# A change to a kernel

A Trainium2 kernel in Tile. Each change is traced through the code before it is run; then its result is given, and at the end why.

## The inputs

From the reference program:

~~~python
D_MODEL = 1024
BATCH = 1
SEQ = 1024
DEPTH = 1
GRID_W = 64
CTX_LEN = 256
ATT_HEADS = 16
ATT_KV_HEADS = 4
ATT_HEAD_DIM = 64
ATT_GROUP = ATT_HEADS // ATT_KV_HEADS
WINDOW = 128
ATT_BLOCK = 128
ROPE_BASE = 10000.0
ATT_SCALE = ATT_HEAD_DIM ** -0.5
ML_HEADS = 4
ML_QK_DIM = 128
ML_V_DIM = 256
ML_CHUNK = 128
D_FF = 2816
CONV_W = 3
EPS = 1e-6
NEG_INF = -1e30
ATT_Q_W = ATT_HEADS * ATT_HEAD_DIM
ATT_KV_W = ATT_KV_HEADS * ATT_HEAD_DIM
ML_QK_W = ML_HEADS * ML_QK_DIM
ML_V_W = ML_HEADS * ML_V_DIM
ML_GATE_W = 2 * 2 * ML_HEADS
IN_SPLITS = (ATT_Q_W, ATT_KV_W, ATT_KV_W, ML_QK_W, ML_QK_W, ML_V_W, ML_V_W, ML_GATE_W, D_MODEL, D_MODEL)
IN_W = ATT_Q_W + 2 * ATT_KV_W + 2 * ML_QK_W + 2 * ML_V_W + ML_GATE_W + 2 * D_MODEL
kernel_name = "hybrid_mlstm_swa_dit_layer"
_drawn_inputs = setup_inputs
def setup_inputs(seed: int = 0) -> dict:
    key = jax.random.key(seed)
    ks = jax.random.split(key, 24)
    f32 = jnp.float32
    def nrm(k, shape, scale):
        return jax.random.normal(k, shape, f32) * scale
    gate_offset = jnp.array([0.0, 3.0], f32).reshape(1, 1, 2, 1)
    return {
        "x": nrm(ks[0], (BATCH, SEQ, D_MODEL), 1.0),
        "c": nrm(ks[1], (BATCH, D_MODEL), 1.0),
        "ctx": nrm(ks[2], (BATCH, CTX_LEN, D_MODEL), 1.0),
        "c_ctx": nrm(ks[3], (D_MODEL,), 1.0),
        "w_mod": nrm(ks[4], (DEPTH, D_MODEL, 6 * D_MODEL), 0.5 * D_MODEL ** -0.5),
        "b_mod": nrm(ks[5], (DEPTH, 6 * D_MODEL), 0.02),
        "norm1_w": 1.0 + nrm(ks[6], (DEPTH, D_MODEL), 0.02),
        "w_in": nrm(ks[7], (DEPTH, D_MODEL, IN_W), D_MODEL ** -0.5),
        "q_norm_w": 1.0 + nrm(ks[8], (DEPTH, ATT_HEAD_DIM), 0.02),
        "k_norm_w": 1.0 + nrm(ks[9], (DEPTH, ATT_HEAD_DIM), 0.02),
        "attn_sink": nrm(ks[10], (DEPTH, ATT_HEADS), 0.5),
        "ml_gate_b": gate_offset + nrm(ks[11], (DEPTH, 2, 2, ML_HEADS), 0.3),
        "ml_norm_w": 1.0 + nrm(ks[12], (DEPTH, ML_V_W), 0.02),
        "w_branch_att": nrm(ks[13], (DEPTH, ATT_Q_W, D_MODEL), ATT_Q_W ** -0.5),
        "w_branch_ml": nrm(ks[14], (DEPTH, ML_V_W, D_MODEL), ML_V_W ** -0.5),
        "w_out": nrm(ks[15], (DEPTH, D_MODEL, D_MODEL), D_MODEL ** -0.5),
        "norm2_w": 1.0 + nrm(ks[16], (DEPTH, D_MODEL), 0.02),
        "w_up": nrm(ks[17], (DEPTH, D_MODEL, 2 * D_FF), D_MODEL ** -0.5),
        "conv_w": nrm(ks[18], (DEPTH, CONV_W, 2 * D_FF), CONV_W ** -0.5),
        "conv_b": nrm(ks[19], (DEPTH, 2 * D_FF), 0.02),
        "w_down": nrm(ks[20], (DEPTH, D_FF, D_MODEL), D_FF ** -0.5),
    }
def setup_inputs(seed=0):
    import zlib
    import numpy as np
    out = dict(_drawn_inputs(seed))
    spreads = {}
    factors = {'ctx': 4.151,
     'b_mod': 2.872,
     'norm1_w': 8.0,
     'q_norm_w': 8.0,
     'k_norm_w': 8.0,
     'attn_sink': 8.0,
     'ml_norm_w': 33.067,
     'norm2_w': 8.0,
     'conv_b': 8.0}
    for name, (base, spread) in spreads.items():
        noise = np.random.default_rng([zlib.crc32(name.encode()), seed]).standard_normal(out[name].shape)
        drawn = base * np.exp(spread * noise) if base else spread * noise
        out[name] = jnp.asarray(drawn.astype(out[name].dtype))
    for name, factor in factors.items():
        out[name] = (out[name] * factor).astype(out[name].dtype)
    return out
~~~

## The kernel

This version passes the check below. Parts that the changes do not touch are left out, as marked.

~~~python
import math
from contextlib import ExitStack, nullcontext
import concourse.bass as bass
import concourse.tile as tile
from concourse import mybir
from concourse._compat import with_exitstack
F32 = mybir.dt.float32
F32R = mybir.dt.float32r
AF = mybir.ActivationFunctionType
ALU = mybir.AluOpType
AX = mybir.AxisListType
PSUM = bass.MemoryType.PSUM
# ... lines 13 to 16 left out
NCTX = 256
# ... lines 18 to 20 left out
NCB = NCTX // P
NBLK = NT // P
HD = 64
# ... lines 24 to 41 left out
class Weights:
# ... lines 43 to 50 left out
    def pair(self, src, n, block=None):
# ... lines 52 to 59 left out
        h, lo = self.halves(i, n)
# ... lines 61 to 63 left out
    def halves(self, i, n):
        h = self.hp.tile([P, 2, self.W], F32R, tag="h", name=f"{self.name}h{i}")[:, :, :n]
        lo = self.lp.tile([P, 2, self.W], F32R, tag="l", name=f"{self.name}l{i}")[:, :, :n]
        return h, lo
# ... lines 68 to 85 left out
def layer_kernel(ctx: ExitStack, tc: tile.TileContext, A: dict, out: bass.AP, dbg=None):
# ... lines 87 to 124 left out
    kx_d = dr.tile([NCB, P, MLH * DQK], F32, name="kx_d")
    vx_d = dr.tile([NCB, P, MLH * DV], F32, name="vx_d")
# ... lines 127 to 133 left out
    with ExitStack() as st:
        at = attention_setup(E, st)
        stage_startup(E, at)
# ... lines 137 to 140 left out
        if dbg.get("stop") != "hT":
            stage_attention(E, st, at)
# ... lines 143 to 201 left out
def attention_setup(E, st):
    nc, tc, A = E.nc, E.tc, E.A
    ap = st.enter_context(tc.tile_pool(name="at1", bufs=1, reuse_waits="tile"))
    at = Ctx()
# ... lines 206 to 233 left out
    Vc = ap.tile([P, NCB, NKV, P], F32R, name="Vc")
    at.__dict__.update(maskA=maskA, mask7=mask7, nsink=nsink, sink=sink, qw=qw, TA=TA, TB=TB, KcA=KcA, KcB=KcB, Vc=Vc, constants=constants, tables=tables)
    return at
def stage_startup(E, at):
# ... lines 238 to 240 left out
    with ExitStack() as st:
# ... lines 242 to 258 left out
        def load(i):
            t = block(f"x{i}")
            src = A["ctx"][i * P : (i + 1) * P] if i < NCB else A["x"][(i - NCB) * P : (i - NCB + 1) * P]
            nc.sync.dma_start(t, src)
            return t
        def norm(i, t, late=None):
            junk = wp.tile([P, D], F32, tag="junk", name=f"xj{i}", bufs=1)
            with ExitStack() as pin:
                if late is not None:
                    pin.enter_context(tc.issue_after(late.ins))
                if i >= NCB + 3:
# ... lines 270 to 300 left out
        def turn_context(k2):
            pt = tp_tile(f"xct{k2}")
            for j in range(2):
                for c in range(NCB):
# ... lines 305 to 313 left out
        for i in range(2):
# ... lines 315 to 323 left out
            if i == 0:
                modulation(0)
                for c in range(NCB):
# ... lines 327 to 329 left out
        at.constants()
# ... lines 331 to 347 left out
        def both(ps, w, n, ks):
            for k in ks:
                for c in range(NCB):
# ... lines 351 to 360 left out
        def latents(n):
            for _ in range(min(n, len(pieces))):
                t, k = pieces.pop(0)
                if k == 0:
                    for c in range(4):
                        norm(NCB + 4 * t + c, X[4 * t + c], wts.last if t == 0 and c >= 2 else None)
                latent(t, k)
        pkc = [mm_tile(f"pkc{c}") for c in range(NCB)]
        both(pkc, wkc, 256, range(0, KT, 2))
        kc = [wp.tile([P, 256], F32, tag="kc", name=f"kc{c}", bufs=2) for c in range(NCB)]
        for c in range(NCB):
# ... lines 372 to 374 left out
        for c in range(4):
            X[c] = load(NCB + c)
        ps2 = s_tile("pvc")
        pvc = [ps2[:, c * 512 : (c + 1) * 512] for c in range(NCB)]
        both(pvc, wvc, 256, range(0, KT, 2))
        def context_values(prior):
            for c in range(NCB):
                pv = pvc[c][:, :256].rearrange("p (h d) -> p h d", d=HD)
                with tc.issue_after(prior[0].ins):
                    copy_act(nc, at.Vc[:, c, :, 0:HD], pv)
                with tc.issue_after(prior[1].ins):
                    nc.vector.tensor_tensor(at.Vc[:, c, :, HD:P], pv, at.Vc[:, c, :, 0:HD].bitcast(F32), op=ALU.subtract)
        def context_keys():
            for c in range(NCB):
# ... lines 389 to 401 left out
                nc.vector.tensor_tensor(kv4, kv4, at.qw[:, 1, None, :].to_broadcast([P, NKV, HD]), op=ALU.mult)
                kk, kl = k_stack(kf, NKV, f"c{c}")
                for src, dst in ((kk, at.KcA), (kl, at.KcB)):
# ... lines 405 to 409 left out
        for i in range(4):
            if i % 2:
                ps2 = s_tile(f"cx{i}")
                pcx = [ps2[:, c * 512 : (c + 1) * 512] for c in range(NCB)]
            else:
                pcx = [mm_tile(f"cx{i}_{c}") for c in range(NCB)]
            w = []
            for k in range(0, KT, 2):
# ... lines 418 to 425 left out
                if i == 1 and k < 4:
                    for c in range(2 * k, 2 * k + 4, 2):
                        X[4 + c // 2] = load(NCB + 4 + c // 2)
            if i == 2:
                at.tables(cs)
            if i == 0:
                context_keys()
            for c in range(NCB):
# ... lines 434 to 445 left out
def stage_attention(E, st, at):
    nc, tc, A, ident, expo, hT, wts, vecT = E.nc, E.tc, E.A, E.ident, E.expo, E.hT, E.wts, E.vecT
    mm_tile, tp_tile, s_tile, attT_d = E.mm_tile, E.tp_tile, E.s_tile, E.attT_d
    maskA, mask7, nsink, sink, TA, TB = at.maskA, at.mask7, at.nsink, at.sink, at.TA, at.TB
    KcA, KcB, Vc = at.KcA, at.KcB, at.Vc
# ... lines 451 to 457 left out
    def proj(g, b):
# ... lines 459 to 469 left out
        if g == 0:
            nc.vector.tensor_tensor(E.gtile[:, NCB + b], ps[:, 384:400], E.gb, op=ALU.add)
# ... lines 472 to 495 left out
    def stacks(g, b):
# ... lines 497 to 507 left out
        halves = slice(0, HD), slice(HD, P)
        for r in range(2):
            hi, lo = halves[r], halves[1 - r]
# ... lines 511 to 513 left out
        for r in range(2):
            hi, lo = halves[r], halves[1 - r]
# ... lines 516 to 555 left out
    def pv(g, b):
        n = f"{g}_{b}"
        Ps, b0, b1 = S3.pop((g, b))
        nk = b1 - b0 + NCB
        po = mm_tile(f"po{n}")
        parts = []
        def values(kb, prior=None):
            ph, plo = parts[kb]
# ... lines 564 to 567 left out
        for kb in range(nk):
# ... lines 569 to 574 left out
            parts.append((ph, plo))
# ... lines 576 to 632 left out
    done = 0
    mod_load(E, dp, 0)
    for n in range(N + 5):
        if n % 2 and done < 48:
            mod_product(E, dp, done, 48)
            done += 1
        if n < N:
            proj(*seq[n])
        if 0 <= n - 1 < N:
            stacks(*seq[n - 1])
        if n not in SKIPS and n < N + len(SKIPS):
            filler(n - sum(s < n for s in SKIPS))
        if 0 <= n - 3 < N:
            scores(*seq[n - 3])
        if 0 <= n - 4 < N:
            pv(*seq[n - 4])
        filled()
        if done < 48:
            mod_product(E, dp, done, 48)
            done += 1
def stage_mlstm(E, st):
    nc, tc, A, ident, expo, hT, wts, dr = E.nc, E.tc, E.A, E.ident, E.expo, E.hT, E.wts, E.dr
    mm_tile, tp_tile, s_tile, mlT_d, gtile = E.mm_tile, E.tp_tile, E.s_tile, E.mlT_d, E.gtile
    E.psx_s.close()
    psd = E.psx_s.enter_context(tc.tile_pool(name="ps_d", bufs=2, space=PSUM, reuse_waits="tile"))
    E.d_tile = lambda name: psd.tile([P, 512], F32, tag="d", name=name)
    mp = st.enter_context(tc.tile_pool(name="ml1", bufs=1, reuse_waits="tile"))
    kp = st.enter_context(tc.tile_pool(name="mlk", bufs=13, reuse_waits="tile"))
    vp = st.enter_context(tc.tile_pool(name="mlv", bufs=13, reuse_waits="tile"))
    mlw = mp.tile([P, 2 * MLH], F32, name="mlw")
    nc.sync.dma_start(mlw, A["ml_norm_w"])
    mlmask = mp.tile([P, 2, P], F32, name="mlmask")
    nc.sync.dma_start(mlmask, A["mlmask"])
    ones2 = mp.tile([P, 4], F32, name="ones2")
    nc.gpsimd.memset(ones2, 0.0)
    nc.gpsimd.memset(ones2[:, 0:1], 1.0)
    zz = mp.tile([P, P], F32, name="zz")
    nc.gpsimd.memset(zz, 0.0)
    ones = mp.tile([P, P], F32, name="onesm")
    nc.gpsimd.memset(ones, 1.0)
    def b512(name):
        return bp.tile([P, 512], F32R, tag="b512", name=name)
    H = {}
    def orders(h):
        f = list(range(NBLK))
        bk = [1, 0] + list(range(NBLK - 1, NCB - 1, -1))
        return [(0, f), (1, bk)] if h % 2 == 0 else [(1, bk), (0, f)]
    def v_tiles(h, j, src):
        vh = vp.tile([P, DVA], F32R, tag="VH", name=f"VH{h}_{j}")
        vl = vp.tile([P, DVA], F32R, tag="VL", name=f"VL{h}_{j}")
        nc.gpsimd.tensor_copy(vh[:, DV:DVA], ones2[:, 0:2])
        nc.gpsimd.tensor_copy(vl[:, DV:DVA], ones2[:, 2:4])
        split_from(nc, vh[:, 0:DV], vl[:, 0:DV], src)
        return vh, vl
    def load_kv(h):
        src, w = A["w_ml"][h], []
        for k2 in range(KT // 2):
            if h == 0 or k2 < KT // 2 - 1:
                hi, lo = wts.pair(src[:, 2 * k2 : 2 * k2 + 2, :], 384)
            else:
                hi, lo = wts.halves(f"kv{h}", 384)
                for j in range(2):
                    raw = bp.tile([P, 512], F32, tag="b512", name=f"wr{h}_{j}")[:, :384]
                    nc.sync.dma_start(raw, src[:, 2 * k2 + j, :])
                    E.wkv = split_from(nc, hi[:, j], lo[:, j], raw, both=True)
            w += [(hi[:, j], lo[:, j]) for j in range(2)]
        H.setdefault(h, {})["wkv"] = w
    def proj_kv(h):
        w = H[h].pop("wkv")
        ks, vs = [None] * NBLK, [None] * NBLK
        for j in orders(h)[0][1]:
            k = kp.tile([P, DQK], F32, tag="k", name=f"k{h}_{j}")
            if j < NCB:
                nc.sync.dma_start(k, E.kx_d[j][:, h * DQK : (h + 1) * DQK])
                vr = kp.tile([P, DV], F32, tag="vr", name=f"vr{h}_{j}", bufs=2)
                nc.sync.dma_start(vr, E.vx_d[j][:, h * DV : (h + 1) * DV])
                vs[j] = v_tiles(h, j, vr)
            else:
                ps = mm_tile(f"kv{h}_{j}")
                mm3(nc, ps[:, :384], hT, w, sl((j - NCB) * P, P), sl(0, 384))
# ... lines 713 to 718 stand in the diff
                branch_sums()
        H.setdefault(h, {}).update(k=ks, V=vs)
    def proj_q(h):
        w = wts.load(A["w_mlqo"][h], 384)
        H.setdefault(h, {})["wqo"] = w
        qT = []
        for t in range(2):
            ps = mm_tile(f"q{h}_{t}")
            mm3(nc, ps, w, hT, sl(0, DQK), sl(t * 512, 512))
            qh, ql = b512(f"qh{h}_{t}"), b512(f"ql{h}_{t}")
            split_from(nc, qh, ql, ps)
            qT.append((qh, ql))
        H[h]["qT"] = qT
    def trans_k(h):
        kT = []
        for t in range(2):
            pt = tp_tile(f"kT{h}_{t}")
            for c in range(4):
                nc.tensor.transpose(pt[:, c * P : (c + 1) * P], H[h]["k"][NCB + 4 * t + c], ident)
            kh, kl = b512(f"kh{h}_{t}"), b512(f"kl{h}_{t}")
            split_from(nc, kh, kl, pt)
            kT.append((kh, kl))
        H[h]["kT"] = kT
    def halves(h):
        return (1, 0) if h % 2 == 0 else (0, 1)
    def proj_o(h):
        w = H[h]["wqo"]
        sgs = [rp.tile([P, 2, 512], F32, tag="sg", name=f"sg{h}_{t}", bufs=2) for t in range(2)]
        for t in halves(h):
            for v in range(2):
                ps = mm_tile(f"mo{h}_{t}_{v}")
                mm3(nc, ps, w, hT, sl(DQK + v * P, P), sl(t * 512, 512))
                fn = AF.Sigmoid if h == MLH - 1 else AF.Copy
                nc.scalar.activation(sgs[t][:, v], ps, fn)
        H[h]["sg"] = sgs
    GC = {}
    def gate_math():
        with ExitStack() as s2:
            gp = s2.enter_context(tc.tile_pool(name="gt", bufs=1, reuse_waits="tile"))
            def t128(name):
                return gp.tile([P, P], F32, name=name)
            lf = gp.tile([P, NBLK, 8], F32, name="lf")
            gv = gtile.rearrange("p j (d f h) -> p j d f h", d=2, f=2)
            fin = gp.tile([P, NBLK, 8], F32, name="fin")
            nc.vector.tensor_copy(fin.rearrange("p j (d h) -> p j d h", d=2), gv[:, :, :, 1])
            e = gp.tile([P, NBLK, 8], F32, name="ge")
            nc.scalar.activation(e, fin, AF.Abs)
            nc.scalar.activation(e, e, AF.Exp, scale=-1.0)
            u1 = gp.tile([P, NBLK, 8], F32, name="gu")
            nc.vector.tensor_scalar(u1, e, 1.0, None, op0=ALU.add)
            nc.scalar.activation(lf, u1, AF.Ln)
            r1 = gp.tile([P, NBLK, 8], F32, name="gr")
            nc.vector.tensor_scalar(r1, u1, -1.0, None, op0=ALU.add)
            nc.vector.tensor_tensor(e, e, r1, op=ALU.subtract)
            nc.vector.reciprocal(r1, u1)
            nc.vector.tensor_tensor(e, e, r1, op=ALU.mult)
            nc.vector.tensor_tensor(lf, lf, e, op=ALU.add)
            nc.vector.scalar_tensor_tensor(lf, fin, 0.0, lf, op0=ALU.min, op1=ALU.subtract)
            Ic, Fc = t128("Ic"), t128("Fc")
            nc.gpsimd.memset(Ic, 0.0)
            nc.gpsimd.memset(Fc, 0.0)
            row = gp.tile([1, 2 * P], F32, name="grow_s")
            nc.gpsimd.memset(row[:, 0:P], NEG)
            nc.gpsimd.memset(row[:, P : 2 * P], 0.0)
            def place(dst, src_of):
                d4 = dst.rearrange("p (d x) -> p d x", d=2)
                f3 = d4[:, 0, 0:40].rearrange("p (h j) -> p h j", h=4)
                b3 = d4[:, 1, 0:40].rearrange("p (h j) -> p h j", h=4)
                nc.vector.tensor_copy(f3, src_of(0, 0, NBLK))
                nc.vector.tensor_copy(b3[:, :, 1::-1], src_of(1, 0, NCB))
                nc.vector.tensor_copy(b3[:, :, NBLK - 1 : NCB - 1 : -1], src_of(1, NCB, NBLK))
            place(Ic, lambda d, a, z: gv[:, a:z, d, 0].rearrange("p j h -> p h j"))
            lf4 = lf.rearrange("p j (d h) -> p j d h", d=2)
            place(Fc, lambda d, a, z: lf4[:, a:z, d].rearrange("p j h -> p h j"))
            def to_rows(src, name):
                pt = tp_tile(f"gT{name}")
                nc.tensor.transpose(pt[:, :P], src, ident)
                o = t128(name)
                nc.vector.tensor_copy(o[0:64], pt[0:64, :P])
                nc.vector.tensor_copy(o[64:128], pt[64:128, P - 1 :: -1] if False else pt[64:128, 0:P][:, ::-1])
# ... lines 799 to 851 left out
    def rowidx(d, h, c):
        if d == 0:
            j = c
        else:
            j = (NCB - 1 - c) if c < NCB else NCB + (NBLK - 1 - c)
        return d * 64 + h * NBLK + j
    DM = {}
    def masked(h):
        for i in range(2):
            for d, _ in orders(h):
                t = i ^ d
                u = DM[h, t, d] = wp.tile([P, 4, P], F32, tag="ub", name=f"ub{h}_{t}_{d}", bufs=4)
                r0 = d * 64 + h * NBLK + NCB + 4 * (t if d == 0 else 1 - t)
# ... lines 865 to 871 left out
    def decays(h, pin):
        with pin:
            for i in range(2):
                for d, _ in orders(h):
                    t = i ^ d
                    r0 = d * 64 + h * NBLK + NCB + 4 * (t if d == 0 else 1 - t)
# ... lines 878 to 881 left out
    def states(h):
# ... lines 883 to 885 left out
        def update(d, i, c):
# ... lines 887 to 892 left out
            nc.vector.scalar_tensor_tensor(kl, ks[c], wk, kh.bitcast(F32), op0=ALU.mult, op1=ALU.subtract)
            pd = psd.tile([P, 512], F32, tag="d", name=f"dC{nm}")
            mm3(nc, pd[:, :DVA], [(kh, kl)], [VA[c]], sl(0, P), sl(0, DVA))
            if i == 0:
                Cs[d] = wp.tile([P, DVA], F32, tag=f"C{d}", name=f"C{nm}", bufs=1)
                nc.vector.tensor_copy(Cs[d], pd[:, :DVA])
            else:
                nc.vector.scalar_tensor_tensor(
                    Cs[d], Cs[d], GC["dec"][:, r : r + 1], pd[:, :DVA], op0=ALU.mult, op1=ALU.add
                )
            if i >= NCB - 1:
                ch = wp.tile([P, DVA], F32R, tag=f"CH{d}", name=f"CH{nm}", bufs=3)
                cl = wp.tile([P, DVA], F32R, tag=f"CL{d}", name=f"CL{nm}", bufs=3)
                split_from(nc, ch, cl, Cs[d])
                CHL[d][i + 1] = (ch, cl)
        for i in range(EARLY):
            for d, order in orders(h):
                update(d, i, order[i])
        H[h].update(update=update, CHL=CHL)
    def core(h):
        hd = H[h]
        col = GC["col"]
        qT, kT = hd["qT"], hd["kT"]
        VA, CHL, update = hd["V"], hd["CHL"], hd["update"]
        SD = [[None, None], [None, None]]
        pS = []
        for t in range(2):
            pS.append(mm_tile(f"S{h}_{t}"))
            for c in range(4):
                mm3(nc, pS[t][:, c * P : (c + 1) * P], [kT[t]], [qT[t]], sl(c * P, P), sl(c * P, P))
        for t, d in [(i ^ d, d) for i in range(2) for d, _ in orders(h)]:
            Dm = DM.pop((h, t, d))
            nc.vector.tensor_tensor(Dm, pS[t].rearrange("p (c t) -> p c t", c=4)[:, :: (1, -1)[d]], Dm, op=ALU.mult)
            sh, slo = b512(f"sh{h}_{t}_{d}"), b512(f"sl{h}_{t}_{d}")
            split_from(nc, sh, slo, Dm.rearrange("p c t -> p (c t)"))
            SD[d][t] = (sh, slo)
        hf = rp.tile([P, NB, DV], F32, tag="hf", name=f"hf{h}", bufs=1)
        def output(d, i, c, first):
            r = rowidx(d, h, c)
            nm = f"{h}_{d}_{i}"
            cc = c - NCB
            t, o = cc // 4, (cc % 4) * P
            ps = tp_tile(f"o{nm}")
            mm3(nc, ps[:, :DVA], [SD[d][t]], [VA[c]], sl(o if d == 0 else 3 * P - o, P), sl(0, DVA))
            pi = (E.fl_tile if (i + d) % 2 else tp_tile)(f"i{nm}")
            mm3(nc, pi[:, :DVA], [qT[t]], [CHL[d].pop(i)], sl(o, P), sl(0, DVA))
            num = wp.tile([P, 260], F32, tag="num", name=f"nm{nm}", bufs=3)
            nc.scalar.activation(num[:, :257], pi[:, :257], AF.Copy, scale=col("wI", r))
            nc.vector.tensor_tensor(num[:, :257], num[:, :257], ps[:, :257], op=ALU.add)
            nq = num[:, 256:257]
            nc.vector.scalar_tensor_tensor(num[:, 257:258], nq, -1.0, col("em", r), op0=ALU.mult, op1=ALU.max)
            nc.vector.tensor_tensor(num[:, 257:258], num[:, 257:258], nq, op=ALU.max)
            nc.vector.reciprocal(num[:, 258:259], num[:, 257:258])
            if first:
                nc.gpsimd.tensor_scalar(hf[:, cc], num[:, :DV], num[:, 258:259], 1.0, op0=ALU.mult, op1=ALU.mult)
            else:
                nc.vector.scalar_tensor_tensor(
                    hf[:, cc], num[:, :DV], num[:, 258:259], hf[:, cc], op0=ALU.mult, op1=ALU.add
                )
        seen = set()
        for i in range(NBLK):
            if EARLY <= i < NBLK - 1:
                for d, order in orders(h):
                    update(d, i, order[i])
            if i >= NCB:
                for d, order in orders(h):
                    output(d, i, order[i], order[i] not in seen)
                    seen.add(order[i])
        hd["hf"] = hf
    def readout(h):
        hf, sgs = H[h]["hf"], H[h]["sg"]
        for t in halves(h):
            if h < MLH - 1:
                nc.scalar.activation(sgs[t], sgs[t], AF.Sigmoid)
            rr = rp.tile([P, 8], F32, tag="rr", name=f"rr{h}_{t}", bufs=2)
            for c in range(4):
                junk = rp.tile([P, 512], F32, tag="mo", name=f"rj{h}_{t}_{c}", bufs=2)
                nc.scalar.activation(junk[:, :DV], hf[:, 4 * t + c], AF.Square, accum_out=rr[:, c : c + 1])
            nc.gpsimd.tensor_scalar(rr[:, 0:4], rr[:, 0:4], 1.0 / DV, EPS, op0=ALU.mult, op1=ALU.add)
            nc.gpsimd.tensor_tensor(rr[:, 4:8], rr[:, 0:4], expo[:, 0:4], op=ALU.pow)
# ... lines 973 to 981 stand in the diff
                    nc.tensor.transpose(pt[:, c * P : (c + 1) * P], hf[:, 4 * t + c, v * P : (v + 1) * P], ident)
                o = rp.tile([P, 512], F32, tag="mo", name=f"mo{h}_{t}_{v}", bufs=2)
                nc.vector.scalar_tensor_tensor(o, pt, mlw[:, 2 * h + v : 2 * h + v + 1], sgs[t][:, v], op0=ALU.mult, op1=ALU.mult)
                nc.sync.dma_start(mlT_d[h * DV + v * P : h * DV + (v + 1) * P, t * 512 : (t + 1) * 512], o)
    E.sums_d = {n: dr.tile([P, 4, KT // 2, 512], F32, name=f"{n}_d") for n in ("s_ba", "t_at", "s_bm")}
    SUMS = [(n, i) for n in ("s_ba", "t_at", "s_bm") for i in range(KT // 2)]
    def branch_sums():
        n, i = SUMS.pop(0)
        two = [rp.tile([P, 4, DV], F32, tag="sg", name=f"{n}{i}_{j}", bufs=2) for j in range(2)]
        x, y, z, w = [t.rearrange("p c d -> p (c d)")[:, o : o + 512] for t in two for o in (0, 512)]
        tt = nc.vector.tensor_tensor
        if n[0] == "s":
            wb = A["w" + n[1:]]
            for o, src in ((x, wb[0, :, i]), (y, wb[1, :, i]), (z, wb[1, :, i + 4]), (w, wb[0, :, i + 4])):
                nc.scalar.dma_start(o, src)
            tt(z, y, z, op=ALU.add)
            tt(y, x, y, op=ALU.subtract)
            tt(x, z, x, op=ALU.subtract)
            tt(w, w, x, op=ALU.subtract)
            res = z, x, y, w
        else:
            for o, r, t in ((x, i, 0), (y, i, 1), (w, i + 4, 0), (z, i + 4, 1)):
                nc.scalar.dma_start(o, E.attT_d[r * P : (r + 1) * P, t * 512 : (t + 1) * 512])
            tt(x, y, x, op=ALU.subtract)
            tt(y, z, y, op=ALU.subtract)
            tt(z, z, x, op=ALU.subtract)
            tt(w, w, z, op=ALU.subtract)
            res = x, z, y, w
        for j, o in enumerate(res):
            nc.sync.dma_start(E.sums_d[n][:, j, i], o)
    gate_math()
    bp = st.enter_context(tc.tile_pool(name="mlb", bufs=15, reuse_waits="tile"))
    wp = st.enter_context(tc.tile_pool(name="mlw", bufs=2, reuse_waits="tile"))
    rp = st.enter_context(tc.tile_pool(name="mlr", bufs=2, reuse_waits="tile"))
    load_kv(0)
    proj_kv(0)
    trans_k(0)
    states(0)
    proj_q(0)
    masked(0)
    decays(0, nullcontext())
    for h in range(MLH):
        core(h)
        proj_o(h)
        readout(h)
        if h + 1 < MLH:
            load_kv(h + 1)
        if h + 1 < MLH:
# ... lines 1030 to 1036 stand in the diff
            turn(h)
        if h + 1 < MLH:
            proj_q(h + 1)
            for _ in range((3, 4, 3)[h]):
                branch_sums()
def stage_tail(E, st):
    nc, tc, A, ident, expo, vecT, dr, out, dbg = E.nc, E.tc, E.A, E.ident, E.expo, E.vecT, E.dr, E.out, E.dbg
    attT_d, mlT_d, sga_d, sgm_d = E.attT_d, E.mlT_d, E.sga_d, E.sgm_d
    mm_tile, tp_tile, s_tile = E.mm_tile, E.tp_tile, E.s_tile
    V_N2, V_BM, V_CB, V_CW = 24, 32, 80, 124
    tp1 = st.enter_context(tc.tile_pool(name="tl1", bufs=1, reuse_waits="tile"))
    sX, sA = ExitStack(), ExitStack()
    left = lambda name, bufs: sX.enter_context(tc.tile_pool(name=name, bufs=bufs, reuse_waits="tile"))
    xts = [left(f"xt{i}", 8) for i in range(6)]
    rawp, op4p, op2p = left("ffr", 2), left("ffo", 10), left("ffq", 4)
    xts.append(left("xt6", 8))
    nx = [0]
    def op4(name, dt=F32R):
        return op4p.tile([P, 1024], dt, tag="o4", name=name)
    def op2(name, dt=F32R):
        return op2p.tile([P, 512], dt, tag="o2", name=name)
    def load_raw(src, nm, ks=range(2)):
        raws = {}
        for k4 in ks:
            raws[k4] = raw = rawp.tile([P, 4, 512], F32, tag="raw", name=f"{nm}r{k4}")
            for k2 in range(2):
                E.lastw = nc.sync.dma_start(raw[:, 2 * k2 : 2 * k2 + 2], src[:, 4 * k4 + 2 * k2 : 4 * k4 + 2 * k2 + 2, :])
        return raws
    def load_w(src, nm, gate=None, ks=range(2), raws=None):
        out = []
        for k4 in ks:
            raw = (raws or load_raw(src, nm, [k4]))[k4]
            for k2 in range(2):
                if gate is not None:
                    two = raw[:, 2 * k2 : 2 * k2 + 2]
                    nc.vector.tensor_tensor(two, two, gate[:, None, :].to_broadcast([P, 2, 512]), op=ALU.mult)
                h, lo = op4(f"{nm}h{k4}_{k2}"), op4(f"{nm}l{k4}_{k2}")
                E.wh = split_from(nc, h, lo, raw[:, 2 * k2 : 2 * k2 + 2].rearrange("p k c -> p (k c)"))
                for j in range(2):
                    out.append((h[:, j * 512 : (j + 1) * 512], lo[:, j * 512 : (j + 1) * 512]))
        return out
    xm_d = dr.tile([L, D], F32, name="xm_d")
    y1_d = dr.tile([D, L], F32, name="y1_d")
    sM = ExitStack()
    mp = sM.enter_context(tc.tile_pool(name="tlm", bufs=1, reuse_waits="tile"))
    gp = sM.enter_context(tc.tile_pool(name="tlg", bufs=1, reuse_waits="tile"))
    def x512(name, dt=F32R, pool=None):
        if pool is None:
            pool = nx[0] % 56 // 8
            nx[0] += 1
        return xts[pool].tile([P, 512], dt, tag="x", name=name)
    g1b = tp1.tile([P, D], F32, name="g1b")
    g2b = tp1.tile([P, D], F32, name="g2b")
    m2 = E.m2[:, 1:3]
    tiles = [(n, t, c) for n in range(2) for t in range(2) for c in range(4)]
    def place(n, t, c):
        r0 = n * 512 + c * P
        return slice(r0, r0 + P), slice(t * 512, (t + 1) * 512)
    def ahead(pool, src, tag, nm, bufs, order):
        got, todo = {}, list(order)
        def take(*which):
            while todo and (which not in got or len(got) < bufs - 4):
                j = todo.pop(0)
                got[j] = pool.tile([P, 512], F32, tag=tag, name=f"{nm}{j[0]}{j[1]}{j[2]}", bufs=bufs)
                rs, ts = place(*j)
                nc.scalar.dma_start(got[j], src[rs, ts])
            return got.pop(which, None)
        return take
    t0, t1 = slice(0, 512), slice(512, 1024)
    tt = nc.vector.tensor_tensor
    def factors(src, wb, T, S):
        rows = lambda k, t: lambda k0: src[(k + k0) * P : (k + k0 + 2) * P, t].rearrange("(k p) t -> p k t", p=P)
        cols8 = lambda n, k: lambda k0: wb[n][:, k + k0 : k + k0 + 2]
        sums = lambda s, i: lambda k0: s[:, i, k0 : k0 + 2]
        return [
            (rows(0, t0), cols8(0, 0)), (rows(4, t0), cols8(0, 4)), (sums(T, 1), sums(S, 1)), (sums(T, 0), sums(S, 0)),
            (sums(T, 2), sums(S, 2)), (rows(4, t1), sums(S, 3)), (sums(T, 3), cols8(1, 4)),
        ]
    sd = E.sums_d
    FACT = {
# ... lines 1117 to 1165 left out
        got, before = {}, y1
# ... lines 1167 to 1696 left out
def host_arrays(inp):
# ... lines 1698 to 1729 left out
    def halves(w):
        return np.stack([pk(w[:, :512]), pk(w[:, 512:])])
    a["w_ba"], a["w_bm"], a["w_o"] = halves(f["w_branch_att"][0]), halves(f["w_branch_ml"][0]), halves(f["w_out"][0])
# ... lines 1733 to 1736 left out
    a["w_dn"] = halves(f["w_down"][0])
# ... lines 1738 to 1770 left out
~~~

## The check

Each version is built for the chip and then run in the instruction-level simulator with its race detector on. The run must end, and the outputs must be finite and agree with the reference within bounds. A version can fail by a data race, a semaphore race, a deadlock, NaN or inf, wrong values, a read of memory that it has not written, or a refusal by the build. The simulator fills memory that was never written with NaN and refuses most reads of bytes that still belong to an earlier tile. Tile gives a tile its slot at its first write; tiles of one tag take their slots in the order in which the code first writes them, while other ready work may be reordered; a deadlock over slots is found when the kernel is built.

## Change 1, to the kernel above

~~~diff
--- before.py
+++ after.py
@@ -713,6 +713,9 @@
                 kc = copy_act(nc, k, ps[:, 0:DQK], scale=DQK ** -0.5)
                 vs[j] = v_tiles(h, j, ps[:, 128:384])
             ks[j] = k
+            if h and j >= NCB:
+                at = (2, 4)
+                turn(h - 1, [i for i in range(2) if at[i] == len(vs) - vs.count(None)])
             if h and j == orders(h)[0][1][5]:
                 decays(h, tc.issue_after(kc.ins))
             if h == 0 and j - NCB in (0, 3):
@@ -973,9 +976,9 @@
             for c in range(4):
                 x = hf[:, 4 * t + c]
                 E.turned = nc.vector.tensor_scalar(x, x, rr[:, 4 + c : 5 + c], None, op0=ALU.mult)
-    def turn(h):
+    def turn(h, parts=(0, 1)):
         hf, sgs = H[h]["hf"], H[h]["sg"]
-        for t in halves(h):
+        for t in [halves(h)[i] for i in parts]:
             for v in range(2):
                 pt = tp_tile(f"mt{h}_{t}_{v}")
                 for c in range(4):
@@ -1030,7 +1033,6 @@
             masked(h + 1)
         if h + 1 < MLH:
             proj_kv(h + 1)
-            turn(h)
             trans_k(h + 1)
             states(h + 1)
         if h == MLH - 1:
~~~

### Trace

1. The hunks, in order.
 - Hunk 1, in `proj_kv`: after `ks[j] = k`, for `h` above 0 and `j >= NCB`, calls `turn(h - 1, ...)` with a list picked by `at = (2, 4)`. It touches tp_tile PSUM, tag "mo" (2 slots), `hf`, `sg` and `mlT_d`.
 - Hunk 2: `turn` gains `parts`, indexing `halves(h)`.
 - Hunk 3: removes `turn(h)` between `proj_kv(h + 1)` and `trans_k(h + 1)`.

2. Hunk 2 by value. `halves(0)` is (1, 0), so parts [0] gives t=1 and parts [1] gives t=0. The default `(0, 1)` gives both halves in the former order. Under `if h == MLH - 1:` the call `turn(h)` remains, so head 3 writes all its rows. An empty list makes the loop run no trips, which is legal Python. The new `at` is local to `proj_kv` and replaces no other printed name that function uses.

3. Does `len(vs) - vs.count(None)` reach 2 and 4 inside the guard? `vs = [None] * NBLK`. NBLK is 10: two context blocks (NCTX = 256, P = 128) and eight latent blocks from SEQ 1024. Each trip sets one `vs[j]`, in either branch, before `ks[j] = k`. The count after trip m (from 1) is therefore m.

4. Run for h=1: `orders(1)` puts `bk` first, which is [1, 0, 9, 8, 7, 6, 5, 4, 3, 2].
 - Trip 1: j=1, count 1; `j >= NCB` is false.
 - Trip 2: j=0, count 2; `j >= NCB` is false, so no call is made, although 2 equals `at[0]`.
 - Trip 3: j=9, count 3; the list is empty and `turn(0, [])` writes nothing.
 - Trip 4: j=8, count 4; the list is [1], and `turn(0, [1])` handles t=0.
 - Trips 5 to 10: counts 5 to 10; the lists are empty.
 So part 0 of head 0, the t=1 half, is never turned.

5. Does an even head behave otherwise? For h=2 the order is 0, 1, 2, ..., 9. Count 2 falls on j=1, which is again below NCB; count 3 falls on j=2. `turn(1, [1])` runs at j=3, with `halves(1)` = (0, 1), so t=1 is turned and t=0 is lost. For h=3 the order is again `bk`: count 2 falls on j=0, and `turn(2, [1])` does t=0, losing t=1. All three calls omit part 0.

6. Is there another call that supplies it? Hunk 3 removes the only loop call for heads 0 to 2; the remaining one is for h = 3. `readout` scales `hf` in place (`E.turned = nc.vector.tensor_scalar(x, x, ...)`) but sends nothing to DRAM. The printed write is `nc.sync.dma_start(mlT_d[h * DV + v * P : ..., t * 512 : (t + 1) * 512], o)` in `turn`. Missing areas: rows 0–255, columns 512–1023; rows 256–511, columns 0–511; rows 512–767, columns 512–1023. Each is 256 × 512 floats.

7. Are those bytes read? `stage_tail` takes `mlT_d` from E. The printed `factors(src, wb, T, S)` reads `src[...]` for the row groups from 0 and from 4 in t0 and from 4 in t1, and in SUMS only "t_at" is formed from a branch's data, from `attT_d`. The lines calling it with `mlT_d` are left out, but the mLSTM branch has no other printed route from `turn` into the tail, and `w_bm` multiplies that branch. A complete branch product needs every row and both halves. No printed line fills `mlT_d` beforehand.

8. Could slots fail before that read? Tag "sg" has bufs=2: head h's two tiles are written in `proj_o(h)`, and later `branch_sums` takes the same tag after `proj_q(h + 1)`. The surviving `turn` call lies ahead of that in the code, so the order of first writes stays consistent. The half left unturned merely has earlier last readers. "hf" has one slot, next written in `core(h + 1)`, after `turn(h, [1])`. Tag "mo" cycles as before, with the store as last reader. No cycle appears here.

9. PSUM and engines: `turn` transposes `hf` in float32 to a fresh `tp_tile`, then VectorE reads that one PSUM input plus two SBUF operands; the skill's PSUM page limits VectorE to one PSUM tensor input, which holds. Tile tracks the tiles' dependencies, so moving the call earlier introduces no unordered access in the printed lines. `decays` at `order[5]` (trip 6) uses `kc` from that trip and does not depend on the moved call.

10. Weighing: the omission is certain on every schedule, independent of timing. Building has no printed obstacle. The tail should load parts of `mlT_d` that nothing has written; with memory filled by NaN, the bad read comes before any NaN in the output, which would be its consequence. Forecast: a read of never-written DRAM, with E as the nearest alternative label.

Verdict before the run: it reads memory that it has not written, or goes out of bounds (chance of passing: 3 in 100).

### Result

The version produced NaN or inf.

~~~text
NonfiniteError: mlT_d_65 has 65536 nan elements, 100%
~~~

## Trying a fix

Step 4 already found the fault. The 65536 nan elements in `mlT_d_65` equal one P by 512 block, 128 × 512, wholly unwritten. Both parts need counts reached inside the guard; `NCB + 2` and `NCB + 4` count latent blocks and keep the turns spread through `proj_kv`.

~~~diff
--- before.py
+++ after.py
@@ -715,5 +715,5 @@
             ks[j] = k
             if h and j >= NCB:
-                at = (2, 4)
+                at = (NCB + 2, NCB + 4)
                 turn(h - 1, [i for i in range(2) if at[i] == len(vs) - vs.count(None)])
             if h and j == orders(h)[0][1][5]:
~~~

In both orders the two context blocks come first, so counts 4 and 6 fall on latent trips and each part is turned exactly once per head. The last head keeps its own full call. The new risk is the second turn standing just before `decays` in trip 6, with its PSUM and "mo" slots. All its inputs come from `core`, `proj_o` and `readout` earlier in the code, so a cycle over slots looks unlikely. Chance of passing: 93 in 100.

The patched version passed the check.

The run confirms that both halves of heads 0 to 2 are now stored; the patched version was not run on a chip. The patch cures the fault and gives up nothing of the change, with the parts at trips 4 and 6. Subtracting `NCB` from the count would mend it as well. In the forecast, "All its inputs come from `core`, `proj_o` and `readout`" is false: `turn` also reads `ident` and `mlw`.

## Why change 1 failed

The deciding rule comes from the code: a count value that is reached on a context block must not be tested under a guard that skips those blocks. Before the change, the loop's `turn(h)` went through all of `halves(h)` after `proj_kv(h + 1)`, with no count to meet.

On a chip the same stores are missing, and the tail would take whatever the DRAM held: wrong results, not run.

The trace in hindsight. The cause was reached by the right route, steps 3 to 6 deciding it, and the three missing areas recount correctly. Step 10 expected "a read of never-written DRAM" to be what is reported; the run reported the NaN contents of those same bytes. Step 7 rested on left-out lines for the reader of `mlT_d`; the message shows that its NaN was met, while the reading line stays unprinted. Step 8's slot doubt is settled by the patched version, which makes both calls of `turn` inside `proj_kv` and was built and passed. The trace named no second fault, and the run of the patched version showed none.

To carry over. When a call is split into parts triggered by a running count inside a loop, list the count on each trip that passes the guard, and check that every part is requested exactly once, above all where the guard skips the first trips.
